# A change to a kernel

A Trainium2 kernel in raw Bass. Each change is traced through the code before it is run; then its result is given, and at the end why.

## The inputs

From the reference program:

~~~python
D_MODEL = 1024
BATCH = 1
SEQ = 256
DEPTH = 2
N_A = DEPTH // 2
N_B = DEPTH - N_A
D_FF = 2816
LRU_WIDTH = D_MODEL
LRU_BLOCKS = 4
LRU_BW = LRU_WIDTH // LRU_BLOCKS
CONV_W = 4
LRU_C = 8.0
N_HEADS = 16
HEAD_DIM = 64
D_ATTN = N_HEADS * HEAD_DIM
Q_BLOCK = 128
EPS = 1e-6
GRID_W = 64
CTX_LEN = 256
FOUR_GROUPS = 4
FOUR_GC = D_MODEL // 8
FOUR_WIDTH = FOUR_GROUPS * FOUR_GC
NA_HEADS = 8
NA_HEAD_DIM = D_MODEL // 16
NA_WIDTH = NA_HEADS * NA_HEAD_DIM
NA_WIN_ROWS = 8
NA_WIN_COLS = 16
POOL_SIZES = (2, 4, 8, 16)
POOL_GC = D_MODEL // len(POOL_SIZES)
MLP_HIDDEN = 4 * D_MODEL
N_MOD = 6
RMS_EPS = 1e-6
N_EVEN = (DEPTH + 1) // 2
N_ODD = DEPTH // 2
_drawn_inputs = setup_inputs
def setup_inputs(seed=0):
    out = dict(first_inputs(seed))
    for name, value in second_inputs(seed + 1).items():
        if name != "x":
            out[name + "_2"] = value
    return out
def setup_inputs(seed=0):
    import zlib
    import numpy as np
    out = dict(_drawn_inputs(seed))
    spreads = {}
    factors = {'ffn1_norm': 8.0,
     'mix_norm': 4.568,
     'a_b_r': 8.0,
     'a_b_i': 8.0,
     'kv_norm': 5.112,
     'k_norm': 8.0,
     'q_norm': 8.0,
     'ffn2_norm': 8.0,
     'norm1_g_2': 7.466,
     'norm2_g_2': 14.7,
     'q_norm_g_2': 24.853,
     'k_norm_g_2': 8.0,
     'rpb_2': 64.0,
     'pool_scale_2': 28.168}
    for name, (base, spread) in spreads.items():
        noise = np.random.default_rng([zlib.crc32(name.encode()), seed]).standard_normal(out[name].shape)
        drawn = base * np.exp(spread * noise) if base else spread * noise
        out[name] = __import__('jax').numpy.asarray(drawn.astype(out[name].dtype))
    for name, factor in factors.items():
        out[name] = (out[name] * factor).astype(out[name].dtype)
    return out
~~~

## The kernel

This version passes the check below. Parts that the changes do not touch are left out, as marked.

~~~python
from contextlib import ExitStack
import numpy as np
from concourse import bass, mybir
F32 = mybir.dt.float32
F32R = mybir.dt.float32r
ALU = mybir.AluOpType
ACT = mybir.ActivationFunctionType
AX_X = mybir.AxisListType.X
P = 128
D = 1024
T = 256
NC = D // P
FF = 2816
FFS = FF // P
MLP = 4096
MLS = MLP // P // 2
CONV = 4
HD = 64
EPS = 1e-6
NMOD = 6
BIG = -1e30
UNIT = 1024
RING = 8
AHEAD = 5
FFU = 4 * FFS + 2
MODG = 6
PHASES = [("ffn0", FFU), ("rec", 8), ("gate", 8), ("r", 2), ("i", 2), ("wout", 8), ("ffn1", FFU),
          ("k", 8), ("v", 8), ("ffn2", FFU), ("q", 8), ("wo", 8), ("ffn3", FFU),
          ("fq2", 8), ("k2", 4), ("v2", 4), ("four", 2), ("woe", 8), ("mlp0", 4 * MLS),
          ("pool", 2), ("mlp1", 4 * MLS)]
AT = {}
_n = 0
for _name, _count in PHASES:
    AT[_name] = _n
    _n += _count
UNITS = _n
assert UNITS % RING == 0
SMALL = ["ffn1_0", "ffn1_1", "mix_0", "mix_1", "kv", "ffn2_0", "ffn2_1", "n1_0", "n1_1", "n2_0", "n2_1",
         "cw0", "cw1", "cw2", "cw3", "cb", "br", "bi", "lam", "pscale"]
COL = {n: NC * i for i, n in enumerate(SMALL)}
# ... lines 41 to 44 left out
NSMALL = COL["kg"] + 4
CC = {"ident": 0, "ones": 128, "tri": 256, "headsum": 384, "stick": 512, "colmask": 896, "headbc": 960}
NCONST = CC["headbc"] + NC * P
NLATE = 1024 + 2 * P
STICK = T + P
TABW = 4 * 6 * HD
TY = {n: NC * i for i, n in enumerate(["cond", "cond2", "negabs", "e", "den", "q", "q2", "poly", "sp8", "nsp8", "relu",
                                       "G1", "Gc", "G2", "H1", "H2", "Gp", "na"])}
OPS = {n: i for i, n in enumerate("ffn0 mix0 y ffn1 kv ffn2 mix1 att ffn3 even mixed mlp0 pooled mlp1".split())}
ACC = {n: i for i, n in enumerate("ffn0 rec gate r i wout ffn1 k v ffn2 q wo ffn3 fq2 k2 v2 woe mlp0 pool mlp1".split())}
RD = {n: i for i, n in enumerate("ffn0 rec gate wout ffn1 k v ffn2 q wo ffn3 fq2 k2 v2 woe mlp0 pool mlp1".split())}
NORMS = "start ffn0 wout ffn1 ctx ffn2 wo ffn3 woe mlp0 pool".split()
NRM = {n: i for i, n in enumerate(NORMS)}
HN = {"k": 0, "q": 1, "q2": 2, "k2": 3}
HNP = {"k": 0, "q": 4, "q2": 8, "k2": 10}
HEAD_BANK = {"k": 0, "q": 4, "q2": 4, "k2": 5}
STEPS = {"ffn0": 0, "ffn1": FFS, "ffn2": 2 * FFS, "ffn3": 3 * FFS, "mlp0": 4 * FFS, "mlp1": 4 * FFS + MLS}
class Signals:
    def __init__(self, sem):
        self.params_in = sem("params_in")
        self.consts_in = sem("consts_in")
        self.x_in = sem("x_in")
        self.ctx_in = sem("ctx_in")
        self.late_in = sem("late_in")
# ... lines 69 to 155 left out
def build(nc, stream, x_in, ctx_in, small, consts, late, cnt, tab, out):
    with ExitStack() as es:
        def sb(name, cols, dt=F32):
            return es.enter_context(nc.sbuf_tensor(name, [P, cols], dt))
        raw = sb("raw", RING * UNIT)
        w_hi = sb("w_hi", RING * UNIT, F32R)
        w_lo = sb("w_lo", RING * UNIT, F32R)
        x_t = sb("x", NC * T)
        u_hi_t = sb("u_hi", NC * 2 * T, F32R)
        u_lo_t = sb("u_lo", NC * 2 * T, F32R)
# ... lines 166 to 176 left out
        psum = es.enter_context(nc.psum_tensor("psum", [P, 8, 512], F32))
        x = x_t[:, :].rearrange("p (k t) -> p k t", k=NC)
        u_hi = u_hi_t[:, :].rearrange("p (k t) -> p k t", k=NC)
        u_lo = u_lo_t[:, :].rearrange("p (k t) -> p k t", k=NC)
# ... lines 181 to 198 left out
        def ck(t, k=NC):
            return t[:, :].rearrange("p (k t) -> p k t", k=k)
        def col(name, k=0, n=1):
            return prm[:, COL[name] + k:COL[name] + k + n]
        def ty(name, k=0, n=1):
            return tiny[:, TY[name] + k:TY[name] + k + n]
        def half(b):
            return slice(b * 512, (b + 1) * 512)
        def bank2(b):
            return psum[:, b, :].rearrange("p (k t) -> p k t", k=2)
        def over2(row):
            return row.unsqueeze(1).broadcast_to([P, 2, T])
        def sem(name):
            return es.enter_context(nc.semaphore(name))
        S = Signals(sem)
        raw_landed = [sem(f"raw_landed{n}") for n in range(RING // 2)]
        tab_in = [sem(f"tab_in{n}") for n in range(2)]
        block = es.enter_context(nc.Block())
        @block.sync
        def _(sp):
            sp.dma_start(prm[:, :], small).then_inc(S.params_in, 16)
            sp.dma_start(x_t[:, :], x_in).then_inc(S.x_in, 16)
            def load(pair, src, i=0):
                slot = pair % (RING // 2)
                sp.dma_start(raw[:, 2 * slot * UNIT:2 * (slot + 1) * UNIT], src).then_inc(raw_landed[slot], 16)
            for pair in range(RING // 2):
                load(pair, stream[pair])
                if pair == 0:
                    sp.dma_start(cst[:, :], consts).then_inc(S.consts_in, 16)
            with sp.Fori(1, UNITS // RING) as i:
                for slot in range(RING // 2):
                    sp.wait_ge(S.lo_ready, RING * i + 2 * slot + 2 - RING)
                    load(slot, stream[i * (RING // 2) + slot])
            sp.wait_ge(S.out_done, 4 * 16)
        @block.gpsimd
        def _(pool):
            gp = nc.gpsimd
            def sum_squares(n):
                for b in range(1, 4):
                    pool.wait_ge(S.sq_ready, 4 * n + b + 1)
                    if b > 1:
                        pool.wait_ge(S.pool_sum, 3 * n + b - 1)
                    a = buf[4][:, half(0)]
                    gp.tensor_tensor(a, a, buf[4][:, half(b)], ALU.add).then_inc(S.pool_sum, 1)
                pool.wait_ge(S.pool_sum, 3 * n + 3)
                gp.tensor_tensor(buf[4][:, 0:T], buf[4][:, 0:T], buf[4][:, T:2 * T], ALU.add).then_inc(S.ssq_ready, 1)
            for n, name in enumerate(NORMS):
                if name == "ctx":
                    pool.dma_start(buf[3][:, :], ctx_in).then_inc(S.ctx_in, 16)
                if name == "woe":
                    pool.wait_ge(S.acc_ready, 4 * ACC["ffn3"] + 4)
                    pool.dma_start(buf5[:, 0:NLATE], late).then_inc(S.late_in, 16)
                    pool.wait_ge(S.v2_turned, 4)
                    pool.dma_start(buf[2][:, 0:TABW], tab[0]).then_inc(tab_in[0], 16)
                    pool.wait_ge(S.mixed_lo, 4)
                    pool.dma_start(buf[4][:, 0:TABW], tab[1]).then_inc(tab_in[1], 16)
                    pool.wait_ge(S.normed, HNP["k2"] + 4)
                    pool.dma_start(cst[:, CC["headbc"]:CC["headbc"] + 4 * T], cnt).then_inc(S.cnt_in, 16)
                sum_squares(n)
        @block.scalar
        def _(act):
            sc = nc.scalar
            nxt = [0]
            def split_hi(c, i=0):
                slot = c % RING
                act.wait_ge(raw_landed[slot // 2], 16 * (c // RING + 1 + i))
                if c >= RING or not isinstance(i, int):
                    act.wait_ge(S.unit_used, RING * i + c - RING + 2)
                u = slice(slot * UNIT, (slot + 1) * UNIT)
                sc.activation(w_hi[:, u], raw[:, u], ACT.Copy).then_inc(S.hi_ready, 1)
            def pump_to(last):
                while nxt[0] <= min(last, UNITS - 1):
                    split_hi(nxt[0])
                    nxt[0] += 1
            def x_updated(name, b):
                if name == "start":
                    act.wait_ge(S.x_in, 16)
                    act.wait_ge(S.params_in, 16)
                else:
                    act.wait_ge(S.acc_read, 4 * RD[name] + b + 1)
            def square(n, src, b):
                if b == 0 and n:
                    act.wait_ge(S.ms_psum, n)
                sc.activation(buf[4][:, half(b)], src[:, half(b)], ACT.Square).then_inc(S.sq_ready, 1)
            def root(n):
                act.wait_ge(S.ms_ready, n + 1)
                sc.activation(root_t[:, 0:T], ms[:, 0:T], ACT.Sqrt).then_inc(S.root_ready, 1)
            def gain_operand(gain, name, norm=True):
                for b in range(4):
                    x_updated(name, b)
                    for k in (2 * b, 2 * b + 1):
                        sc.activation(u_hi[:, k, 0:T], x[:, k, :], ACT.Identity, scale=col(gain, k))\
                          .then_inc(S.operand_hi, 1)
                    if norm:
                        square(NRM[name], x_t, b)
                if norm:
                    root(NRM[name])
            def norm_only(name):
                for b in range(4):
                    x_updated(name, b)
                    square(NRM[name], x_t, b)
                root(NRM[name])
            def buffer_operand(src, ready, base=0):
                for b in range(4):
                    act.wait_ge(ready, base + b + 1)
                    sc.activation(u_hi[:, 2 * b:2 * b + 2, 0:T], ck(src)[:, 2 * b:2 * b + 2, :], ACT.Copy)\
                      .then_inc(S.operand_hi, 2)
            def swiglu(name):
                c0, h0, g0 = AT[name], STEPS[name], MODG * int(name[3])
                assert nxt[0] == c0 + AHEAD
                def copy_rows(g):
                    act.wait_ge(S.mod_rows, g + 1)
                    if not isinstance(g, int) or g:
                        act.wait_ge(S.mod_turned, g)
                    sc.activation(mod_rows, psum[0:4, 6, :], ACT.Copy).then_inc(S.mod_copied, 1)
                def hidden(j, par, c, i=0, n_units=4):
                    act.wait_ge(S.up_scaled, h0 + j + 1)
                    sc.activation(sil, t2[:, 0:T], ACT.Silu).then_inc(S.gated, 1)
                    split_hi(c, i)
                    if n_units > 1:
                        split_hi(c + 1, i)
                    act.wait_ge(S.hid_f32, h0 + j + 1)
                    sc.activation(hid_hi[:, par, 0:T], h32[:, 0:T], ACT.Copy).then_inc(S.hid_hi_ready, 1)
                    for n in range(2, n_units):
                        split_hi(c + n, i)
                for n in range(5):
                    split_hi(c0 + n + AHEAD)
                with act.Fori(0, (FFS - 2) // 4) as i:
                    for s in range(4):
                        hidden(4 * i + s, s % 2, c0 + 5 + 4 * s + AHEAD, 2 * i)
                        if s == 1:
                            copy_rows(g0 + i)
                hidden(FFS - 2, 0, c0 + FFU - 5 + AHEAD)
                hidden(FFS - 1, 1, c0 + FFU - 1 + AHEAD, n_units=1)
                copy_rows(g0 + MODG - 1)
                nxt[0] = c0 + FFU + AHEAD
            def sqrelu(name):
                c0, h0 = AT[name], STEPS[name]
                assert nxt[0] == c0 + AHEAD
                def hidden(j, par):
                    act.wait_ge(S.hid_f32, h0 + j + 1)
                    sc.activation(hid_hi[:, par, :], h32, ACT.Copy).then_inc(S.hid_hi_ready, 1)
                pump_to(c0 + 1 + AHEAD)
                with act.Fori(0, (MLS - 2) // 2) as i:
                    for s in range(2):
                        c = c0 + 2 + 4 * s + AHEAD
                        split_hi(c, i)
                        split_hi(c + 1, i)
                        hidden(2 * i + s, s)
                        split_hi(c + 2, i)
                        split_hi(c + 3, i)
                nxt[0] = c0 + 4 * MLS - 6 + AHEAD
                pump_to(c0 + 4 * MLS - 5 + AHEAD)
                hidden(MLS - 2, 0)
                pump_to(c0 + 4 * MLS - 3 + AHEAD)
                hidden(MLS - 1, 1)
                pump_to(c0 + 4 * MLS - 1 + AHEAD)
            def head_norm(name, t, pieces, w):
                for b in range(pieces):
                    act.wait_ge(S.acc_read, 4 * RD["fq2" if name == "q2" else name] + b + 1 + (2 if name == "q2" else 0))
                    sc.activation(buf[4][:, half(b)], t[:, half(b)], ACT.Square).then_inc(S.head_sq, 1)
            def head_root(name, w):
                act.wait_ge(S.head_ms, HN[name] + 1)
                sc.activation(root_t[0:16, 0:w], ms[0:16, 0:w], ACT.Sqrt).then_inc(S.head_root, 1)
            act.wait_ge(S.params_in, 16)
            sc.activation(ty("cond", n=16), col("cond", n=16), ACT.Silu).then_inc(S.cond_silu, 1)
            act.wait_ge(S.cond_silu, 1)
            sc.activation(cond[:, :, 0:2], ty("cond", n=16).rearrange("p (k c) -> p k c", c=2), ACT.Copy).then_inc(S.cond_hi_ready, 1)
            act.wait_ge(S.lam_abs, 1)
            sc.activation(ty("e", n=NC), ty("negabs", n=NC), ACT.Exp).then_inc(S.lam_exp, 1)
            for b in range(4):
                x_updated("start", b)
                for k in (2 * b, 2 * b + 1):
                    sc.activation(u_hi[:, k, 0:T], x[:, k, :], ACT.Identity, scale=col("ffn1_0", k))\
                      .then_inc(S.operand_hi, 1)
                square(0, x_t, b)
                pump_to(b)
            root(0)
            pump_to(AHEAD - 1)
            swiglu("ffn0")
            gain_operand("mix_0", "ffn0")
            pump_to(AT["rec"] + 7 + 3)
            xc = ck(buf[0])
            for b in range(4):
                act.wait_ge(S.acc_read, 4 * RD["rec"] + b + 1)
                for k in (2 * b, 2 * b + 1):
                    sc.activation(xc[:, k, :], pad[:, k, 0:T], ACT.Identity, bias=col("cb", k), scale=col("cw0", k))\
                      .then_inc(S.conv_first, 1)
            pump_to(AT["gate"] + 7)
            for b in range(4):
                act.wait_ge(S.conv_tap, NC * (CONV - 2) + 2 * b + 2)
                sc.activation(u_hi[:, 2 * b:2 * b + 2, T:2 * T], xc[:, 2 * b:2 * b + 2, :], ACT.Copy)\
                  .then_inc(S.xc_hi, 1)
            pump_to(AT["i"] + 1)
# ... lines 393 to 423 left out
            act.wait_ge(S.acc_ready, 4 * ACC["v"] + 4)
            gain_operand("ffn1_1", "ffn1", norm=False)
            act.wait_ge(S.ctx_in, 16)
            act.wait_ge(S.head_sum, HN["k"] + 1)
# ... lines 428 to 444 left out
            def decay_terms(g):
                act.wait_ge(S.z_masked, g + 1)
                if g:
                    act.wait_ge(S.cum_ready, g)
                sc.activation(sp_t[:, 0:n_att], zs[g % 2][:, 0:n_att], ACT.Abs).then_inc(S.z_abs, 1)
                act.wait_ge(S.z_abs, g + 1)
                sc.activation(sp_t[:, 0:n_att], sp_t[:, 0:n_att], ACT.Exp, scale=-1.0).then_inc(S.e_ready, 1)
                act.wait_ge(S.e_ready, g + 1)
                sc.activation(sp_t[:, 0:n_att], sp_t[:, 0:n_att], ACT.Ln, bias=1.0).then_inc(S.l_ready, 1)
# ... lines 454 to 493 left out
            def na_exp(n):
                act.wait_ge(S.na_max, n + 1)
                e = buf5[:, (n % 2) * 512:(n % 2) * 512 + 512]
                sc.activation(e, e, ACT.Exp, bias=ty("na", 4 * (n % 2) + 1), accum_out=ty("na", 4 * (n % 2) + 2))\
                  .then_inc(S.na_e, 1)
            def na_turn(n):
                h, qt = n // 2, n % 2
                act.wait_ge(S.na_t, n + 1)
                if h >= 2:
                    act.wait_ge(S.na_o, h - 1)
                dst = pt[h % 2].rearrange("p (k q) -> p k q", k=4)[:, :, qt * P:(qt + 1) * P]
                sc.activation(dst, psum[:, 2 + qt, :].rearrange("p (k q) -> p k q", k=4), ACT.Copy)\
                  .then_inc(S.na_tout, 1)
            def na_hi(m):
                act.wait_ge(S.na_o, 2 * m + 2)
                sc.activation(u_hi[:, 4 + m, 0:T], psum[:, 4 + m % 2, 0:T], ACT.Copy).then_inc(S.operand_hi, 1)
# ... lines 510 to 531 left out
            for b in range(4):
                act.wait_ge(S.acc_read, 4 * RD["mlp1"] + b + 1)
                act.dma_start(out[:, half(b)], x_t[:, half(b)]).then_inc(S.out_done, 16)
        @block.vector
        def _(dve):
# ... lines 537 to 539 left out
            def link(ins):
                chain[0] += 1
                ins.then_inc(S.dve_chain, 1)
                dve.wait_ge(S.dve_chain, chain[0])
            def split_lo(c, i=0):
                dve.wait_ge(S.hi_ready, RING * i + c + 1)
                u = slice((c % RING) * UNIT, (c % RING + 1) * UNIT)
                ve.tensor_tensor(w_lo[:, u], raw[:, u], w_hi[:, u].bitcast(F32), ALU.subtract).then_inc(S.lo_ready, 1)
            def pump_to(last):
                while nxt[0] <= min(last, UNITS - 1):
                    split_lo(nxt[0])
                    nxt[0] += 1
            def acc_ready(name, b):
                dve.wait_ge(S.acc_ready, 4 * ACC[name] + b + 1)
            def inverse_root(m, r, y):
                link(ve.reciprocal(y, r))
                link(ve.scalar_tensor_tensor(r, y, -0.5, m, ALU.mult, ALU.mult))
                link(ve.tensor_tensor(r, r, y, ALU.mult))
                return ve.scalar_tensor_tensor(y, r, 1.5, y, ALU.add, ALU.mult)
            def rms(name):
                n = NRM[name]
                dve.wait_ge(S.ms_psum, n + 1)
                ve.tensor_scalar(ms[:, 0:T], psum[:, 7, 0:T], 1.0 / D, EPS, ALU.mult, ALU.add).then_inc(S.ms_ready, 1)
                dve.wait_ge(S.root_ready, n + 1)
                link(inverse_root(ms[:, 0:T], root_t[:, 0:T], rstd[:, :]))
            def update_x(name, coef=None):
                for b in range(4):
                    acc_ready(name, b)
                    if coef is None or isinstance(coef, float):
                        ins = ve.scalar_tensor_tensor(x_t[:, half(b)], psum[:, b, :], coef or 1.0, x_t[:, half(b)],
                                                      ALU.mult, ALU.add)
                    else:
                        for k in (2 * b, 2 * b + 1):
                            ins = ve.scalar_tensor_tensor(x[:, k, :], bank2(b)[:, k % 2, :], coef(k), x[:, k, :],
                                                          ALU.mult, ALU.add)
                    ins.then_inc(S.acc_read, 1)
            def gain_operand_lo(op, gain, first=0):
                for k in range(first, NC):
                    dve.wait_ge(S.operand_hi, NC * OPS[op] + k + 1)
                    ve.scalar_tensor_tensor(u_lo[:, k, 0:T], x[:, k, :], col(gain, k), u_hif[:, k, 0:T],
                                            ALU.mult, ALU.subtract).then_inc(S.operand_ready, 1)
            def update_and_operand(name, op, gain, coef):
                for b in range(5):
                    if b < 4:
                        acc_ready(name, b)
                        ve.scalar_tensor_tensor(x_t[:, half(b)], psum[:, b, :], coef, x_t[:, half(b)],
                                                ALU.mult, ALU.add).then_inc(S.acc_read, 1)
                    if b:
# ... lines 588 to 591 left out
            def buffer_operand_lo(op, src):
                for b in range(4):
                    dve.wait_ge(S.operand_hi, NC * OPS[op] + 2 * b + 2)
                    ve.tensor_tensor(u_lo[:, 2 * b:2 * b + 2, 0:T], ck(src)[:, 2 * b:2 * b + 2, :],
                                     u_hif[:, 2 * b:2 * b + 2, 0:T], ALU.subtract).then_inc(S.operand_ready, 2)
            def full_norm(src, dst, gain, shift, done):
                for b in range(4):
                    link(ve.tensor_tensor(ck(dst)[:, 2 * b:2 * b + 2, :], src[:, 2 * b:2 * b + 2, :],
                                          over2(rstd[:, :]), ALU.mult))
                    for k in (2 * b, 2 * b + 1):
                        ins = ve.tensor_scalar(ck(dst)[:, k, :], ck(dst)[:, k, :], gain(k), shift(k),
                                               ALU.mult, ALU.add)
                    ins.then_inc(done, 1)
            def swiglu(name):
                c0, h0, g0 = AT[name], STEPS[name], MODG * int(name[3])
                l, j0 = int(name[3]) // 2, 4 * MODG * (int(name[3]) % 2)
                assert nxt[0] == c0 + AHEAD, (name, nxt[0], c0)
                def hidden(j, par, c, i=0, n_units=4):
                    dve.wait_ge(S.up_ready, h0 + j + 1)
                    ve.tensor_tensor(t2.rearrange("p (k t) -> p k t", k=2), bank2(4 + par), over2(rstd[:, :]),
                                     ALU.mult).then_inc(S.up_scaled, 1)
                    split_lo(c, i)
                    dve.wait_ge(S.gated, h0 + j + 1)
                    ve.tensor_tensor(h32[:, 0:T], sil, t2[:, T:2 * T], ALU.mult).then_inc(S.hid_f32, 1)
                    if n_units > 1:
                        split_lo(c + 1, i)
                    dve.wait_ge(S.hid_hi_ready, h0 + j + 1)
                    ve.tensor_tensor(hid_lo[:, par, 0:T], h32[:, 0:T], hid_hif[:, par, 0:T], ALU.subtract)\
                      .then_inc(S.hid_ready, 1)
                    for n in range(2, n_units):
                        split_lo(c + n, i)
                for n in range(5):
                    split_lo(c0 + n + AHEAD)
                with dve.Fori(0, (FFS - 2) // 4) as i:
                    for s in range(4):
                        hidden(4 * i + s, s % 2, c0 + 5 + 4 * s + AHEAD, 2 * i)
                        if s == 2:
                            modulation(l, j0 + 4 * i, g0 + i)
                hidden(FFS - 2, 0, c0 + FFU - 5 + AHEAD)
                hidden(FFS - 1, 1, c0 + FFU - 1 + AHEAD, n_units=1)
                modulation(l, j0 + 4 * MODG - 4, g0 + MODG - 1)
                nxt[0] = c0 + FFU + AHEAD
            def modulation(l, j, g):
                dve.wait_ge(S.mod_turned, g + 1)
                where = bass.ds(j, 4) if not isinstance(j, int) else slice(j, j + 4)
                ve.tensor_reduce(mod[:, l, where, :], psum[:, 7, 0:16].rearrange("p (m t c) -> p m c t", m=4, t=2),
                                 AX_X, ALU.add).then_inc(S.mod_read, 1)
            def modulation_bias(l):
                dve.wait_ge(S.mod_read, 2 * MODG * (l + 1))
                bias = prm[:, COL["bmod"] + 48 * l:COL["bmod"] + 48 * (l + 1)].unsqueeze(2).broadcast_to([P, 48, 2])
                link(ve.tensor_tensor(mod[:, l, :, :], mod[:, l, :, :], bias, ALU.add))
            def part(l, n, k=None, c=0):
                if k is None:
                    return mod[:, l, NC * n:NC * (n + 1), c]
                return mod[:, l, NC * n + k, c:c + 1]
            def scale_gain(dst, l, n, gain, c=0):
                link(ve.scalar_tensor_tensor(ty(dst, n=NC), part(l, n, c=c), 1.0, col(gain, n=NC), ALU.add, ALU.mult))
            def sqrelu(name):
                c0, h0 = AT[name], STEPS[name]
                assert nxt[0] == c0 + AHEAD
                def hidden(j, par, c, i=0):
                    dve.wait_ge(S.up_ready, h0 + j + 1)
                    ve.tensor_scalar(t2, psum[:, 4 + par, :], 0.0, None, ALU.max).then_inc(S.up_scaled, 1)
                    dve.wait_ge(S.up_scaled, h0 + j + 1)
                    ve.tensor_tensor(h32, t2, t2, ALU.mult).then_inc(S.hid_f32, 1)
                    split(c, i)
                    split(c + 1, i)
                    dve.wait_ge(S.hid_hi_ready, h0 + j + 1)
                    ve.tensor_tensor(hid_lo[:, par, :], h32, hid_hif[:, par, :], ALU.subtract).then_inc(S.hid_ready, 1)
                    split(c + 2, i)
                    split(c + 3, i)
                last = min(c0 + 4 * MLS + AHEAD, UNITS)
                def split(c, i):
                    if not isinstance(i, int) or c < last:
                        split_lo(c, i)
                pump_to(c0 + 1 + AHEAD)
                with dve.Fori(0, (MLS - 2) // 2) as i:
                    for s in range(2):
                        hidden(2 * i + s, s, c0 + 2 + 4 * s + AHEAD, i)
                hidden(MLS - 2, 0, c0 + 4 * MLS - 6 + AHEAD)
                hidden(MLS - 1, 1, c0 + 4 * MLS - 2 + AHEAD)
                nxt[0] = last
            def head_norm(name, t, chunks, w, gain, b0):
                n = HN[name]
                dve.wait_ge(S.head_sum, n + 1)
                ve.tensor_scalar(ms[0:16, 0:w], psum[0:16, HEAD_BANK[name], 0:w], 1.0 / HD, EPS, ALU.mult, ALU.add)\
                  .then_inc(S.head_ms, 1)
                dve.wait_ge(S.head_root, n + 1)
                inverse_root(ms[0:16, 0:w], root_t[0:16, 0:w], head_rs[0:16, 0:w]).then_inc(S.head_rs, 1)
                for b in range(chunks * w // 512):
                    dve.wait_ge(S.head_bc, HNP[name] + b + 1)
                    ve.scalar_tensor_tensor(t[:, half(b)], t[:, half(b)], col(gain), psum[:, b0 + b, :],
                                            ALU.mult, ALU.mult).then_inc(S.normed, 1)
            dve.wait_ge(S.cond_hi_ready, 1)
            ve.tensor_tensor(cond[:, :, 2:4], ty("cond", n=16).rearrange("p (k c) -> p k c", c=2), condf[:, :, 0:2],
                             ALU.subtract)\
              .then_inc(S.cond_ready, 1)
            link(ve.tensor_scalar(ty("relu", n=NC), col("lam", n=NC), -1.0, 0.0, ALU.mult, ALU.max))
            link(ve.tensor_scalar(ty("q", n=NC), col("lam", n=NC), 0.0, None, ALU.max))
            link(ve.tensor_tensor(ty("negabs", n=NC), ty("relu", n=NC), ty("q", n=NC), ALU.add))
            ve.tensor_scalar(ty("negabs", n=NC), ty("negabs", n=NC), -1.0, None, ALU.mult).then_inc(S.lam_abs, 1)
            pump_to(0)
            gain_operand_lo("ffn0", "ffn1_0")
            pump_to(3)
            rms("start")
            pump_to(AHEAD - 1)
            dve.wait_ge(S.lam_exp, 1)
            e, den, q, q2, poly = (ty(n, n=NC) for n in ("e", "den", "q", "q2", "poly"))
            link(ve.tensor_scalar(den, e, 2.0, None, ALU.add))
            link(ve.reciprocal(den, den))
            link(ve.tensor_tensor(q, e, den, ALU.mult))
            link(ve.tensor_tensor(q2, q, q, ALU.mult))
            link(ve.tensor_scalar(poly, q2, 1.0 / 15, None, ALU.mult))
            for m in (13, 11, 9, 7, 5, 3):
                link(ve.scalar_tensor_tensor(poly, poly, 1.0 / m, q2, ALU.add, ALU.mult))
            link(ve.scalar_tensor_tensor(poly, poly, 1.0, q, ALU.add, ALU.mult))
            link(ve.scalar_tensor_tensor(poly, poly, 2.0, ty("relu", n=NC), ALU.mult, ALU.add))
            ve.tensor_scalar(ty("sp8", n=NC), poly, 8.0, None, ALU.mult).then_inc(S.lam_ready, 1)
            ve.tensor_scalar(ty("nsp8", n=NC), poly, -8.0, None, ALU.mult).then_inc(S.lam_ready, 1)
            swiglu("ffn0")
            update_and_operand("ffn0", "mix0", "mix_0", 0.5)
# ... lines 713 to 721 left out
            for tap in range(1, CONV):
                for k in range(NC):
                    if tap == 1:
                        dve.wait_ge(S.conv_first, k + 1)
                    else:
                        dve.wait_ge(S.conv_tap, NC * (tap - 2) + k + 1)
                    ve.scalar_tensor_tensor(xc[:, k, :], pad[:, k, tap:tap + T], col(f"cw{tap}", k), xc[:, k, :],
# ... lines 729 to 814 left out
            def heads4(t):
                return t[:, 0:n_att].rearrange("p (h c) -> p h c", h=4)
            def mask_scores(g):
                dve.wait_ge(S.z_ready, g + 1)
                if g >= 2:
                    dve.wait_ge(S.o_ready, g - 1)
                if g == 0:
                    dve.wait_ge(S.consts_in, 16)
                ve.scalar_tensor_tensor(heads4(zs[g % 2]), psum[:, 0:4, 0:STICK], HD ** -0.5,
                                        stick.unsqueeze(1).broadcast_to([P, 4, STICK]), ALU.mult, ALU.add)\
                  .then_inc(S.z_masked, 1)
            def softplus(g):
                dve.wait_ge(S.l_ready, g + 1)
                ve.scalar_tensor_tensor(sp_t[:, 0:n_att], zs[g % 2][:, 0:n_att], 0.0, sp_t[:, 0:n_att],
                                        ALU.max, ALU.add).then_inc(S.sp_ready, 1)
# ... lines 830 to 892 left out
            def na_scores(n):
# ... lines 894 to 907 left out
                link(ve.tensor_reduce(ty("na", a), s, AX_X, ALU.max))
                ve.tensor_scalar(ty("na", a + 1), ty("na", a), -1.0, None, ALU.mult).then_inc(S.na_max, 1)
            def na_normalise(n):
                s = buf5[:, (n % 2) * 512:(n % 2) * 512 + 512]
                a = 4 * (n % 2)
                dve.wait_ge(S.na_e, n + 1)
                link(ve.reciprocal(ty("na", a + 3), ty("na", a + 2)))
                ve.tensor_scalar(s, s, ty("na", a + 3), None, ALU.mult).then_inc(S.na_p, 1)
            def na_lo(m):
                dve.wait_ge(S.operand_hi, NC * OPS["mixed"] + 4 + m + 1)
                ve.tensor_tensor(u_lo[:, 4 + m, 0:T], psum[:, 4 + m % 2, 0:T], u_hif[:, 4 + m, 0:T],
                                 ALU.subtract).then_inc(S.operand_ready, 1)
# ... lines 920 to 935 left out
            W = T + 16
            def pieces(g):
                return [buf[g][:, n * 2 * W:(n + 1) * 2 * W].rearrange("p (k t) -> p k t", k=2) for n in range(3)]
# ... lines 939 to 977 left out
        def _(pe):
            te = nc.tensor
            def unit_ready(c, i=0):
                pe.wait_ge(S.lo_ready, RING * i + c + 1)
            def operand(name, k):
                pe.wait_ge(S.operand_ready, NC * OPS[name] + k + 1)
            def read(name, b):
                pe.wait_ge(S.acc_read, 4 * RD[name] + b + 1)
            def norm_sum(name):
                n = NRM[name]
                pe.wait_ge(S.ssq_ready, n + 1)
                if n == 0:
                    pe.wait_ge(S.consts_in, 16)
                te.matmul(psum[:, 7, 0:T], ones, buf[4][:, 0:T], start=True, stop=True).then_inc(S.ms_psum, 1)
            def product(dst, c, at, hi, lo, first, last):
                w = slice((c % RING) * UNIT + at, (c % RING) * UNIT + at + P)
                ins = te.matmul(dst, w_hi[:, w], hi, start=first, stop=False, skip_group_check=True)
                if begun[0] != c:
                    ins.then_inc(S.unit_used, 1)
                    begun[0] = c
                te.matmul(dst, w_hi[:, w], lo, start=False, stop=False, skip_group_check=True)
                return te.matmul(dst, w_lo[:, w], hi, start=False, stop=last, skip_group_check=True)
            begun = [-1]
            def all_k(c, i, dst, op=None):
                unit_ready(c, i)
                for k in range(NC):
                    if op:
                        operand(op, k)
                    ins = product(dst, c, k * P, u_hi[:, k, 0:T], u_lo[:, k, 0:T], k == 0, k == NC - 1)
                return ins
            def one_k(c, i, hi, lo, b0, first, last, free=None):
                unit_ready(c, i)
                for n in range(NC):
                    if free and n % 2 == 0:
                        free(n // 2)
                    ins = product(bank2(b0 + n // 2)[:, n % 2, :], c, n * P, hi, lo, first and n % 2 == 0, last)
                    if last and n % 2:
                        ins.then_inc(S.acc_ready, 1)
            def project(name, op, b0, free=None, hooks={}):
                for k in range(NC):
                    operand(op, k)
                    one_k(AT[name] + k, 0, u_hi[:, k, 0:T], u_lo[:, k, 0:T], b0, k == 0, k == NC - 1,
                          free if k == 0 else None)
                    if k in hooks:
                        hooks[k]()
            def block_diagonal(name, b0, t0, ready):
                for n in range(4):
# ... lines 1025 to 1033 left out
                    ins.then_inc(S.acc_ready, 1)
            def modulate(c, i, q, g):
                unit_ready(c, i)
                if q == 0 and not (isinstance(g, int) and g == 0):
                    pe.wait_ge(S.mod_copied, g)
                if q == 0 and not isinstance(g, int):
                    pe.wait_ge(S.mod_read, g - 1)
                for kk in range(2):
                    at = slice((c % RING) * UNIT + kk * 512, (c % RING) * UNIT + (kk + 1) * 512)
                    k = 2 * q + kk
                    ins = te.matmul(psum[0:4, 6, :], cond[:, k, :], w_hi[:, at], start=k == 0, stop=False,
                                    skip_group_check=True)
                    if kk == 0:
                        ins.then_inc(S.unit_used, 1)
                    ins = te.matmul(psum[0:4, 6, :], cond[:, k, :], w_lo[:, at], start=False, stop=k == NC - 1,
                                    skip_group_check=True)
                if q == 3:
                    ins.then_inc(S.mod_rows, 1)
            def turn_modulation():
                for m in range(4):
                    ins = te.transpose(psum[:, 7, 4 * m:4 * m + 4], mod_rows[:, m * P:(m + 1) * P], ident[0:4, 0:4])
                ins.then_inc(S.mod_turned, 1)
            def up(c, i, j, par, h0, op=None):
                if not isinstance(j, int) or j >= 2:
                    pe.wait_ge(S.up_scaled, h0 + j - 1)
                all_k(c, i, bank2(4 + par)[:, 0, :], op)
                all_k(c + 1, i, bank2(4 + par)[:, 1, :]).then_inc(S.up_ready, 1)
            def swiglu(name, norm):
                c0, h0, g0 = AT[name], STEPS[name], MODG * int(name[3])
                def down(j, par, c, i=0, first=False, last=False):
                    pe.wait_ge(S.hid_ready, h0 + j + 1)
                    one_k(c, i, hid_hi[:, par, 0:T], hid_lo[:, par, 0:T], 0, first, last)
                if g0 == 0:
                    pe.wait_ge(S.cond_ready, 1)
                for q in range(2):
                    modulate(c0 + q, 0, q, g0)
                up(c0 + 2, 0, 0, 0, h0, name)
                norm_sum(norm)
                modulate(c0 + 4, 0, 2, g0)
                up(c0 + 5, 0, 1, 1, h0)
                modulate(c0 + 7, 0, 3, g0)
                pe.wait_ge(S.ms_ready, NRM[norm] + 1)
                down(0, 0, c0 + 8, first=True)
                with pe.Fori(0, (FFS - 2) // 4) as i:
                    for s in range(4):
                        j, c = 2 + 4 * i + s, c0 + 9 + 4 * s
                        up(c, 2 * i, j, s % 2, h0)
                        modulate(c + 2, 2 * i, s, g0 + i + 1)
                        if s == 0:
                            turn_modulation()
                        down(j - 1, 1 - s % 2, c + 3, 2 * i)
                pe.wait_ge(S.mod_copied, g0 + MODG)
                pe.wait_ge(S.mod_read, g0 + MODG - 1)
                turn_modulation()
                down(FFS - 1, 1, c0 + FFU - 1, last=True)
            def sqrelu(name):
                c0, h0 = AT[name], STEPS[name]
                def down(j, par, c, i=0, first=False, last=False):
                    pe.wait_ge(S.hid_ready, h0 + j + 1)
                    for n in range(2):
                        one_k(c + n, i, hid_hi[:, par, n * T:(n + 1) * T], hid_lo[:, par, n * T:(n + 1) * T], 0,
                              first and n == 0, last and n == 1)
                up(c0, 0, 0, 0, h0, name)
                up(c0 + 2, 0, 1, 1, h0)
                down(0, 0, c0 + 4, first=True)
                with pe.Fori(0, (MLS - 2) // 2) as i:
                    for s in range(2):
                        j, c = 2 + 2 * i + s, c0 + 6 + 4 * s
                        up(c, i, j, s, h0)
                        down(j - 1, 1 - s, c + 2, i)
                down(MLS - 1, 1, c0 + 4 * MLS - 2, last=True)
            def head_sums(name, sq, chunks, w, free):
                b = HEAD_BANK[name]
                free()
                for m in range(chunks):
                    pe.wait_ge(S.head_sq, HNP[name] + (m * w) // 512 + 1)
                    ins = te.matmul(psum[0:16, b, 0:w], headsum[:, m, :], sq[:, m * w:(m + 1) * w],
                                    start=m == 0, stop=m == chunks - 1)
                ins.then_inc(S.head_sum, 1)
            def head_spread(name, chunks, w, b0, free=lambda b: None):
                pe.wait_ge(S.head_rs, HN[name] + 1)
                per = 512 // w
                for m in range(chunks):
                    b = b0 + m // per
                    if m % per == 0:
                        free(m // per)
                    ins = te.matmul(psum[:, b, (m % per) * w:(m % per + 1) * w], headbc[:, m, :], head_rs[0:16, 0:w],
                                    start=m % per == 0, stop=True, skip_group_check=True)
                    if m % per == per - 1:
                        ins.then_inc(S.head_bc, 1)
# ... lines 1124 to 1127 left out
            def xc_ready(n):
                pe.wait_ge(S.xc_lo, n + 1)
            def r_free(n):
                xc_ready(n)
                read("rec", n)
            def i_free(n):
                xc_ready(n)
                read("gate", n)
# ... lines 1136 to 1140 left out
            def kv_norm():
                pe.wait_ge(S.mod_read, 2 * MODG)
                norm_sum("ffn1")
            def k_sums():
                head_sums("k", buf[4], NC, T, lambda: read("k", 0))
            def k_spread():
                head_spread("k", NC, T, 0, lambda b: read("k", b))
# ... lines 1148 to 1246 left out
            def token_dft(g):
# ... lines 1248 to 1250 left out
                if g < 2:
                    pe.wait_ge(S.head_ms, HN["q2"] + 1 + g)
                else:
                    pe.wait_ge(S.dft1_out, g - 1)
                for qt in range(2):
# ... lines 1256 to 1260 left out
            for g in range(4):
# ... lines 1262 to 1265 left out
                if g:
                    pe.wait_ge(S.mixed_lo, g)
                te.matmul(psum[:, 6, 0:T], dftc[:, 0:P], ab[:, 0:T], start=True, stop=False)
                te.matmul(psum[:, 6, 0:T], dftc[:, P:2 * P], ab[:, T:2 * T], start=False, stop=True)\
                  .then_inc(S.dft2, 1)
                pe.wait_ge(S.mixed_lo, g + 1)
# ... lines 1272 to 1274 left out
                unit_ready(c)
                product(psum[:, 7, 0:T], c, (g % 2) * P, hid_hi[:, g % 2, 0:T], hid_lo[:, g % 2, 0:T], True, True)\
                  .then_inc(S.dft3, 1)
            q2, k2 = ck(buf[0])[:, 4:8, :], ck(buf[1], 4)
            vt = ck(buf[3], 4)
            pt = [buf[0][:, 0:1024], buf5[:, 1024:2048]]
            def na_scores(n):
                h, qt = n // 2, n % 2
                m, p0 = h // 2, HD * (h % 2)
                if n == 0:
                    pe.wait_ge(S.normed, HNP["k2"] + 4)
                if n >= 2:
                    pe.wait_ge(S.na_s, n - 1)
                te.matmul(psum[:, n % 2, :], q2[p0:p0 + HD, m, qt * P:(qt + 1) * P], k2[p0:p0 + HD, m, :],
                          start=True, stop=True).then_inc(S.na_z, 1)
            def na_turn(n):
                qt = n % 2
                p = buf5[:, (n % 2) * 512:(n % 2) * 512 + 512]
                pe.wait_ge(S.na_p, n + 1)
                if n >= 2:
                    pe.wait_ge(S.na_tout, n - 1)
                for kt in range(4):
                    ins = te.transpose(psum[:, 2 + qt, kt * P:(kt + 1) * P], p[:, kt * P:(kt + 1) * P], ident)
                ins.then_inc(S.na_t, 1)
# ... lines 1299 to 1323 left out
def weight_stream(w):
    units = np.zeros((UNITS, P, UNIT), np.float32)
    def k_in(m):
        return m.reshape(-1, P, D)
    def n_out(m):
        return m.reshape(NC, P, -1, P).transpose(2, 1, 0, 3).reshape(-1, P, D)
    def blocks(m):
        return m.reshape(2, 2, 2, P, 2, P).transpose(0, 3, 1, 2, 4, 5).reshape(2, P, UNIT)
    def halves(m):
        return m.reshape(4, 2, P, 512).transpose(0, 2, 1, 3).reshape(4, P, UNIT)
    mods = w["w_mod_2"].reshape(2, 4, 2, P, 12, 512).transpose(0, 4, 1, 3, 2, 5).reshape(-1, P, UNIT)
    for f, (w13, w2) in enumerate([("ffn1_w13", "ffn1_w2"), ("ffn2_w13", "ffn2_w2")] * 2):
        l, c0 = f // 2, AT[f"ffn{f}"]
        u13, u2 = n_out(w[w13][l]), k_in(w[w2][l])
        m0 = 4 * MODG * f
        units[c0:c0 + 2] = mods[m0:m0 + 2]
        for j in range(FFS):
            c = c0 + 2 + 4 * j - (j > 0)
            units[c], units[c + 1], units[c + 2] = u13[j], u13[FFS + j], mods[m0 + 2 + j]
            if j:
                units[c + 3] = u2[j - 1]
        units[c0 + FFU - 1] = u2[FFS - 1]
    for m, name in enumerate(["mlp0", "mlp1"]):
        c0 = AT[name]
        u1, u2 = n_out(w["w_mlp1_2"][m]), k_in(w["w_mlp2_2"][m])
        for j in range(MLS):
            c = c0 + 4 * j - 2 * (j > 0)
            units[c:c + 2] = u1[2 * j:2 * j + 2]
            if j:
                units[c + 2:c + 4] = u2[2 * j - 2:2 * j]
        units[c0 + 4 * MLS - 2:c0 + 4 * MLS] = u2[2 * MLS - 2:]
    a_in, w_even, w_kv = w["a_w_in"][0], w["w_in_even_2"][0], w["w_kv"]
    whole = {"gate": a_in[:, :D], "rec": a_in[:, D:], "wout": w["a_w_out"][0], "k": w_kv[:, :D], "v": w_kv[:, D:],
             "q": w["b_w_q"][0], "wo": w["b_w_o"][0], "fq2": w_even[:, :D], "woe": w["w_out_even_2"][0]}
    for name, m in whole.items():
        units[AT[name]:AT[name] + 8] = k_in(m)
    for name, m in {"r": w["a_w_r"][0], "i": w["a_w_i"][0], "pool": w["w_pool_2"][0]}.items():
        units[AT[name]:AT[name] + 2] = blocks(m)
    units[AT["k2"]:AT["k2"] + 4] = halves(w_even[:, D:D + 512])
    units[AT["v2"]:AT["v2"] + 4] = halves(w_even[:, D + 512:])
    four = w["w_four_2"][0].transpose(1, 0, 2).reshape(P, 4 * P)
    units[AT["four"], :, :2 * P], units[AT["four"] + 1, :, :2 * P] = four[:, :2 * P], four[:, 2 * P:]
    return units.reshape(UNITS // 2, 2, P, UNIT).transpose(0, 2, 1, 3).reshape(UNITS // 2, P, 2 * UNIT)
def by_feature(v):
    return v.reshape(NC, P).T
# ... lines 1369 to 1384 left out
def shape_constants():
# ... lines 1386 to 1388 left out
    cst[:, CC["ones"]:CC["ones"] + P] = 1.0
    cst[:, CC["tri"]:CC["tri"] + P] = p[:, None] >= p[None, :]
    for m in range(NC):
        for half in range(2):
            h = 2 * m + half
            cst[HD * half:HD * (half + 1), CC["headsum"] + 16 * m + h] = 1.0
            cst[h, CC["headbc"] + P * m + HD * half:CC["headbc"] + P * m + HD * (half + 1)] = 1.0
    diagonal = np.where(p[:, None] < p[None, :], 0.0, BIG)
    cst[:, CC["stick"]:CC["stick"] + P] = diagonal
    cst[:, CC["stick"] + T:CC["stick"] + STICK] = diagonal
    c = np.arange(64)
    start = np.clip(c - 8, 0, 48)
    window = (c[None, :] >= start[:, None]) & (c[None, :] < start[:, None] + 16)
    cst[:, CC["colmask"]:CC["colmask"] + HD] = np.tile(np.where(window, 0.0, BIG), (2, 1))
    late = np.zeros((P, NLATE), np.float32)
# ... lines 1404 to 1414 left out
def bias_windows(rpb):
    wide = np.zeros((8, 15, 3 * 64), np.float32)
    wide[:, :, 64:64 + 31] = rpb
    tab = np.zeros((2, P, 4, 6, 64), np.float32)
    for c in range(64):
        at = 64 + 15 - c
        rows = wide[:, :, at:at + 64]
        tab[:, c] = rows[:, 5:11].reshape(2, 4, 6, 64)
        tab[:, 64 + c] = rows[:, 4:10].reshape(2, 4, 6, 64)
    return tab.reshape(2, P, TABW)
def kernel(**inputs):
# ... lines 1426 to 1428 left out
    def tokens(v):
        return np.ascontiguousarray(v.reshape(T, NC, P).transpose(2, 1, 0).reshape(P, NC * T))
    cst, late, cnt = shape_constants()
    arrays = {"stream": weight_stream(w), "x_in": tokens(w["x"][0]), "ctx_in": tokens(w["ctx_2"][0]),
              "small": small_params(w), "consts": cst, "late": late, "cnt": cnt, "tab": bias_windows(w["rpb_2"][0])}
    nc = bacc.Bacc("TRN2", target_bir_lowering=False, num_devices=1)
    args = {}
    for name, a in arrays.items():
        arrays[name] = np.ascontiguousarray(a)
        args[name] = nc.dram_tensor(name, a.shape, mybir.dt.from_np(a.dtype), kind="ExternalInput").ap()
    out = nc.dram_tensor("out", (P, NC * T), F32, kind="ExternalOutput").ap()
# ... lines 1440 to 1443 left out
~~~

## The check

Each version is built for the chip and then run in the instruction-level simulator with its race detector on. The run must end, and the outputs must be finite and agree with the reference within bounds. A version can fail by a data race, a semaphore race, a deadlock, NaN or inf, wrong values, a read of memory that it has not written, or a refusal by the build. The simulator fills memory that was never written with NaN and refuses most reads of bytes that still belong to an earlier tile.

## Change 1, to the kernel above

~~~diff
--- before.py
+++ after.py
@@ -21,7 +21,7 @@
 BIG = -1e30
 UNIT = 1024
 RING = 8
-AHEAD = 5
+AHEAD = 6
 FFU = 4 * FFS + 2
 MODG = 6
 PHASES = [("ffn0", FFU), ("rec", 8), ("gate", 8), ("r", 2), ("i", 2), ("wout", 8), ("ffn1", FFU),
@@ -217,13 +217,14 @@
         @block.sync
         def _(sp):
             sp.dma_start(prm[:, :], small).then_inc(S.params_in, 16)
-            sp.dma_start(x_t[:, :], x_in).then_inc(S.x_in, 16)
             def load(pair, src, i=0):
                 slot = pair % (RING // 2)
                 sp.dma_start(raw[:, 2 * slot * UNIT:2 * (slot + 1) * UNIT], src).then_inc(raw_landed[slot], 16)
             for pair in range(RING // 2):
                 load(pair, stream[pair])
                 if pair == 0:
+                    sp.dma_start(x_t[:, :], x_in).then_inc(S.x_in, 16)
+                if pair == 2:
                     sp.dma_start(cst[:, :], consts).then_inc(S.consts_in, 16)
             with sp.Fori(1, UNITS // RING) as i:
                 for slot in range(RING // 2):
@@ -311,7 +312,7 @@
                     if not isinstance(g, int) or g:
                         act.wait_ge(S.mod_turned, g)
                     sc.activation(mod_rows, psum[0:4, 6, :], ACT.Copy).then_inc(S.mod_copied, 1)
-                def hidden(j, par, c, i=0, n_units=4):
+                def hidden(j, par, c, i=0, n_units=4, rows=None):
                     act.wait_ge(S.up_scaled, h0 + j + 1)
                     sc.activation(sil, t2[:, 0:T], ACT.Silu).then_inc(S.gated, 1)
                     split_hi(c, i)
@@ -319,15 +320,15 @@
                         split_hi(c + 1, i)
                     act.wait_ge(S.hid_f32, h0 + j + 1)
                     sc.activation(hid_hi[:, par, 0:T], h32[:, 0:T], ACT.Copy).then_inc(S.hid_hi_ready, 1)
+                    if rows is not None:
+                        copy_rows(rows)
                     for n in range(2, n_units):
                         split_hi(c + n, i)
                 for n in range(5):
                     split_hi(c0 + n + AHEAD)
                 with act.Fori(0, (FFS - 2) // 4) as i:
                     for s in range(4):
-                        hidden(4 * i + s, s % 2, c0 + 5 + 4 * s + AHEAD, 2 * i)
-                        if s == 1:
-                            copy_rows(g0 + i)
+                        hidden(4 * i + s, s % 2, c0 + 5 + 4 * s + AHEAD, 2 * i, rows=g0 + i if s == 1 else None)
                 hidden(FFS - 2, 0, c0 + FFU - 5 + AHEAD)
                 hidden(FFS - 1, 1, c0 + FFU - 1 + AHEAD, n_units=1)
                 copy_rows(g0 + MODG - 1)
@@ -366,15 +367,15 @@
             sc.activation(cond[:, :, 0:2], ty("cond", n=16).rearrange("p (k c) -> p k c", c=2), ACT.Copy).then_inc(S.cond_hi_ready, 1)
             act.wait_ge(S.lam_abs, 1)
             sc.activation(ty("e", n=NC), ty("negabs", n=NC), ACT.Exp).then_inc(S.lam_exp, 1)
+            pump_to(1)
             for b in range(4):
                 x_updated("start", b)
                 for k in (2 * b, 2 * b + 1):
                     sc.activation(u_hi[:, k, 0:T], x[:, k, :], ACT.Identity, scale=col("ffn1_0", k))\
                       .then_inc(S.operand_hi, 1)
                 square(0, x_t, b)
-                pump_to(b)
+            pump_to(AHEAD - 1)
             root(0)
-            pump_to(AHEAD - 1)
             swiglu("ffn0")
             gain_operand("mix_0", "ffn0")
             pump_to(AT["rec"] + 7 + 3)
@@ -690,11 +691,10 @@
             link(ve.tensor_scalar(ty("q", n=NC), col("lam", n=NC), 0.0, None, ALU.max))
             link(ve.tensor_tensor(ty("negabs", n=NC), ty("relu", n=NC), ty("q", n=NC), ALU.add))
             ve.tensor_scalar(ty("negabs", n=NC), ty("negabs", n=NC), -1.0, None, ALU.mult).then_inc(S.lam_abs, 1)
-            pump_to(0)
+            pump_to(1)
             gain_operand_lo("ffn0", "ffn1_0")
-            pump_to(3)
+            pump_to(AHEAD - 1)
             rms("start")
-            pump_to(AHEAD - 1)
             dve.wait_ge(S.lam_exp, 1)
             e, den, q, q2, poly = (ty(n, n=NC) for n in ("e", "den", "q", "q2", "poly"))
             link(ve.tensor_scalar(den, e, 2.0, None, ALU.add))
@@ -1065,13 +1065,11 @@
                     one_k(c, i, hid_hi[:, par, 0:T], hid_lo[:, par, 0:T], 0, first, last)
                 if g0 == 0:
                     pe.wait_ge(S.cond_ready, 1)
-                for q in range(2):
+                for q in range(4):
                     modulate(c0 + q, 0, q, g0)
-                up(c0 + 2, 0, 0, 0, h0, name)
+                up(c0 + 4, 0, 0, 0, h0, name)
                 norm_sum(norm)
-                modulate(c0 + 4, 0, 2, g0)
-                up(c0 + 5, 0, 1, 1, h0)
-                modulate(c0 + 7, 0, 3, g0)
+                up(c0 + 6, 0, 1, 1, h0)
                 pe.wait_ge(S.ms_ready, NRM[norm] + 1)
                 down(0, 0, c0 + 8, first=True)
                 with pe.Fori(0, (FFS - 2) // 4) as i:
@@ -1336,12 +1334,14 @@
         l, c0 = f // 2, AT[f"ffn{f}"]
         u13, u2 = n_out(w[w13][l]), k_in(w[w2][l])
         m0 = 4 * MODG * f
-        units[c0:c0 + 2] = mods[m0:m0 + 2]
+        units[c0:c0 + 4] = mods[m0:m0 + 4]
         for j in range(FFS):
-            c = c0 + 2 + 4 * j - (j > 0)
-            units[c], units[c + 1], units[c + 2] = u13[j], u13[FFS + j], mods[m0 + 2 + j]
+            c = c0 + 4 + 2 * j if j < 2 else c0 + 4 * j + 1
+            units[c], units[c + 1] = u13[j], u13[FFS + j]
+            if j > 1:
+                units[c + 2] = mods[m0 + 2 + j]
             if j:
-                units[c + 3] = u2[j - 1]
+                units[c + (2 if j == 1 else 3)] = u2[j - 1]
         units[c0 + FFU - 1] = u2[FFS - 1]
     for m, name in enumerate(["mlp0", "mlp1"]):
         c0 = AT[name]
~~~

### Trace

**Step 1. The hunks.**
- `AHEAD` 5→6: how far `w_hi`/`w_lo` slots are filled ahead in the ring of 8.
- sync: the `x_in` load moves behind pair 0, `consts` behind pair 2 (`x_in`, `consts_in`).
- ACT `hidden`/`swiglu`: `copy_rows` (bank 6 to `mod_rows`, `mod_copied`) moves between the hi copy and splits 3 and 4.
- ACT start: `pump_to(1)` first, `pump_to(AHEAD - 1)` before `root(0)`.
- DVE start: `pump_to(1)`, then `pump_to(AHEAD - 1)` before `rms`.
- PE `swiglu`: four `modulate` calls (bank 6), then `up` at c0+4 and c0+6 (banks 4, 5).
- `weight_stream`: matching host layout.

**Step 2. Does the layout match PE?** FFS=22, FFU=90. Host: mods at c0..c0+3; j=0 at 4,5; j=1 at 6,7, with u2[0] at 8; j=2 at 9,10, mod m0+4 at 11, u2[1] at 12; j=21 at 85,86, mod m0+23 at 87, u2[20] at 88, u2[21] at 89. PE: modulate 0..3, up 4/5, up 6/7, down 8, loop `c0 + 9 + 4 * s` plus 16i. At i=4, s=3: up 85/86, modulate 87, down 88, then 89. Every unit agrees, and the 24 mods form six groups of four.

**Step 3. Startup.** ACT and DVE split units 0..5 with only `raw_landed` and `hi_ready` waits, since `c >= RING` is false. PE needs 0..5 before `norm_sum`, because up 0 uses 4 and 5. DVE's `pump_to(AHEAD - 1)` precedes `rms("start")`, and ACT's precedes `root(0)`, so `ms_psum` can be reached. The first use of x waits `x_in`; `norm_sum` waits `consts_in` at n==0, and `ident` is used only later. The later DMAs are covered by their own semaphores.

**Step 4. Can a ring slot be overwritten too early?** `split_hi(c)` waits `unit_used` ≥ c-6, so unit c-7 has completed its first matmul. The tensor page of the Trainium skill says matmuls complete in program order, so c-8 is finished. The formula does not contain `AHEAD`, so a larger lead only waits longer. In `product`, `begun` gives one increment per new c; `modulate` gives its own at kk==0. The raw reload waits `lo_ready`. The danger is a cycle, not a race.

**Step 5. swiglu prelude.** ACT splits c0+6..c0+10; the last needs c0+3 begun, which is modulate q=3. That needs lo of c0+3, already split. For g0=6, q=0 waits `mod_copied` 6, raised by the final `copy_rows(g0 + MODG - 1)` of the previous swiglu. No cycle.
Hidden(0) splits 11,12 (needing 4,5, already done since `up_ready`), then 13,14 (needing 6,7, which is up 1 without an `up_scaled` wait).

**Step 6. A middle trip, hidden(j), j≥1.** Splits are c0+4j+11..+14, needing +4 (down j-1), +5, +6 (up j+1), +7 (modulate). Down j-1 waits `hid_ready` of j-1, done. Up j+1 waits `up_scaled` for j-1, done. Their lo units +5,+6 were split in hidden(j-2) (for j=1, in the prelude), and +7 first in hidden(j-1). These close.
Is +7 blocked when it is q=0? That is j=4i+1: modulate waits `mod_copied` g0+i+1. `copy_rows(g0+i)` raises it, and now stands before splits 3 and 4 of that very hidden. Left in the old place ACT would wait for itself; the `if rows is not None` line closes that. The copy itself waits `mod_rows` g0+i+1, from a modulate ahead of down j-1, and `mod_turned` g0+i, from trip i-1. The `mod_read` g0+i wait is met by DVE's s==2 reduction of trip i-1. At i=0, g0=0 the values are 1, 0, 0.

**Step 7. Bank and buffer hazards.** Bank 6: the next q=0 waits `mod_copied`, after the ACT read. `mod_rows`: rewriting waits `mod_turned`. Bank 7: turning follows the `ms_ready` wait in trip 0 and `mod_read` later. `hid_hi[par]` at j is overwritten only after `up_scaled` j, and up j follows down j-2 on PE. Banks 4/5 keep their `up_scaled` guard.

**Step 8. swiglu tail.** hidden(20) splits 91..94, needing 84..87; 87 is a q=3 modulate with no extra wait. hidden(21) splits 95, needing 88, down 20, whose `hid_ready` was raised before. Then `nxt` = c0+96, as on DVE.

**Step 9. sqrelu.** Splits are c0+8+4j..+11+4j, needing 4j+1, 4j+2 before hi(j) and 4j+3, 4j+4 after. 4j+4 is down(j), waiting `hid_ready` j; DVE raises that before its own splits 3 and 4, and its unit was split lo in hidden(j-1). Loop end at j=13: c0+63. For mlp1, c0+64=UNITS, so 63 is the last real unit and the loop does not run over; `pump_to` caps ACT and `c < last` caps DVE. For mlp0, DVE splits 64..69 and skips 70, 71; ACT pumps to 69. Counts match.

**Step 10. Between phases.** After ffn0, `pump_to(AT["rec"] + 7 + 3)` starts from rec+6 and remains monotone. The asserts require c0+6 before each later swiglu or sqrelu. Unit c0+5 now needs c0-2 begun, and in a swiglu PE needs lo of c0+5 before `norm_sum`, so there the pumps must stand ahead of `rms` and `root`. For mlp1 the new need is pool unit 0. Those pump calls lie in the omitted ranges; their placement cannot be settled.

**Step 11. Weighing.** Every printed cycle closes, the layout is consistent, and the end of the stream fits exactly. The riskiest new access is split c0+4j+14 against the q=0 modulate, closed by `copy_rows(rows)` before it. The residual risk is a deadlock from an unprinted pump between phases. The forecast is a pass.

Verdict before the run: it passes the check (chance of passing: 83 in 100).

### Result

The version deadlocked.

~~~text
DeadlockException: Deadlock detected!
simulate(): machine quiescent with 19 timeline(s) still parked — deadlock:
  core 0 I-1782: parked on SemWait { wait: SyncWait { sync_type: semaphore, id: 109, ant_name: Some("unit_used"), wait_mode: sem_ge_imm, wait_value: Some(509), wait_reg: None }, receive_overhead_ns: 8 }
  core 0 I-209: parked on SemWait { wait: SyncWait { sync_type: semaphore, id: 114, ant_name: Some("sq_ready"), wait_mode: sem_ge_imm, wait_value: Some(38), wait_reg: None }, receive_overhead_ns: 35 }
  core 0 I-3731: parked on SemWait { wait: SyncWait { sync_type: semaphore, id: 107, ant_name: Some("hi_ready"), wait_mode: sem_ge_imm, wait_value: Some(516), wait_reg: None }, receive_overhead_ns: 7 }
[cut]
~~~

## Trying a fix

ACT is parked on `unit_used` 509: `split_hi(515)` waits 515-8+2. DVE is parked on `hi_ready` 516, `split_lo(515)`. `sq_ready` 38 is Pool's first wait of norm `mlp0`, downstream; the list is cut. `AT["mlp0"]` is 446, so 515 is c0+69. Step 9's pattern fails at j=15: with no up(16), unit c0+62 (508) is the first of `down(MLS - 1)`. PE needs `hid_ready` 88+16=104 for it, but DVE raises that only after `split(c + 1, i)`. ACT needs 508 begun before converting 515, which that split awaits: a cycle. `AHEAD` 6 set it off; at 5, that split needed only c0+61, of down(14). DVE must raise `hid_ready` before its second split. ACT's tail already copies hi first, and `swiglu` splits nothing there that needs its own down.

~~~diff
--- before.py
+++ after.py
@@ -657,7 +657,7 @@
                     ve.tensor_tensor(h32, t2, t2, ALU.mult).then_inc(S.hid_f32, 1)
                     split(c, i)
-                    split(c + 1, i)
                     dve.wait_ge(S.hid_hi_ready, h0 + j + 1)
                     ve.tensor_tensor(hid_lo[:, par, :], h32, hid_hif[:, par, :], ALU.subtract).then_inc(S.hid_ready, 1)
+                    split(c + 1, i)
                     split(c + 2, i)
                     split(c + 3, i)
~~~

`split(c, i)` at j=15 needs only c0+61, of down(14). Then `hid_ready` 104 lets PE begin unit 508, so 515 can be converted on ACT and DVE. Split order, counts and buffers stay the same; earlier steps only delay one low half that PE needs later. The remaining risk is unit 517: it now needs pool unit 510 begun, and the left-out pumps likely reach it between `mlp0` and `mlp1`, perhaps before the pooled operand is ready. Chance of passing: 70 in 100.

The patched version passed the check.

The patched version ran to its end, so the reordered DVE sequence cures the deadlock; it was not run on a chip. The pump before unit 517 was a guess at left-out lines, and no deadlock came of it. The second split now follows the low half in every `sqrelu` step, though only the last step of `mlp0` needs it; a flag there would leave the other steps as they were.

## Why change 1 failed

A refill may stand ahead of a signal on its own engine only if the unit whose consumption it awaits can begin without that signal. The rule comes from the code's waits: `split_hi` on `unit_used`, `split_lo` on `hi_ready`, `down` on `hid_ready`. Before the change, the refills ahead of the last `hid_ready` reached no unit of the last `down`. The semaphores are real ones, so a chip would hang too (not run); the Trainium skill's page on debugging hangs lists unsatisfiable semaphore waits as a cause.

The trace in hindsight. Step 9 went wrong: "Splits are c0+8+4j..+11+4j, needing 4j+1, 4j+2 before hi(j)", taken to hold for every j. Its counts do match, but it derived the needs and asked only of 4j+4 what gates it on PE.

For j ≤ 14, unit c0+4j+2 is the first unit of up(j+1), which does not wait on `hid_ready` of step j; the step carried that pattern into the peeled j = 15. The step's "4j+4 is down(j)" is likewise false there. It then counted DVE's units 64 to 69 for mlp0 without asking which came before the last `hid_ready`. The printed tail call, `down(MLS - 1, 1, c0 + 4 * MLS - 2, last=True)`, and ACT's final `pump_to` would have shown it.

Steps 10 and 11 placed the remaining risk in unprinted pumps, which did not deadlock in the patched version, and step 11's "Every printed cycle closes" was false. The counts of steps 5, 6 and 8 hold.

To carry over. When a prefetch distance over a slot ring grows, recompute in every step of each phase, the peeled last one included, which unit every refill must see consumed, and whether that unit waits, directly or through another engine, for a signal the same engine raises only after the refill.
